# A change to a kernel

A Trainium2 kernel in raw Bass. Each change is traced through the code before it is run; then its result is given, and at the end why.

## The inputs

From the reference program:

~~~python
D_MODEL = 1024
BATCH = 1
SEQ = 512
DEPTH = 1
GRID_W = 64
CTX_LEN = 256
MIX_WIDTH = D_MODEL
HG_WIDTH = MIX_WIDTH // 2
HG_HEADS = 4
HG_KDIM = 128
HG_KEYS = HG_HEADS * HG_KDIM
HG_VDIM = HG_WIDTH // HG_HEADS
SC_WIDTH = MIX_WIDTH - HG_WIDTH
CONV_W = 3
CHUNK = 32
N_EXPERTS = 16
EC_CAPACITY = 2
EXPERT_DFF = 2 * D_MODEL
N_MOD = 6
EPS = 1e-6
IN_COLS = 3 * HG_KEYS + 2 * HG_WIDTH + 3 * SC_WIDTH
PLE_DIM = 256
NSA_HEADS = 8
NSA_GROUPS = 2
NSA_HPG = NSA_HEADS // NSA_GROUPS
HEAD_DIM = 64
CMP_LEN = 32
CMP_STRIDE = 16
CMP_HIDDEN = 256
SEL_LEN = 64
SEL_TOP = 16
WINDOW = 512
Q_BLOCK = 128
FORCE_SCORE = 1e4
CONV_CH = 512
CONV_WIDTH = 31
D_FF = 2816
FFN_CONV_WIDTH = 3
NEG = -1e30
NSA_Q = NSA_HEADS * HEAD_DIM
NSA_KV = 3 * 2 * NSA_GROUPS * HEAD_DIM
NSA_GATE = 3 * NSA_HEADS
CONV_IN = 2 * CONV_CH
MERGE = 2 * D_MODEL
N_IN = NSA_Q + NSA_KV + NSA_GATE + CONV_IN + MERGE
_drawn_inputs = setup_inputs
def setup_inputs(seed=0):
    out = dict(first_inputs(seed))
    for name, value in second_inputs(seed + 1).items():
        if name != "x":
            out[name + "_2"] = value
    return out
def setup_inputs(seed=0):
    import zlib
    import numpy as np
    out = dict(_drawn_inputs(seed))
    spreads = {}
    factors = {'ctx': 7.592,
     'c_ctx': 8.0,
     'norm_mix': 4.583,
     'norm_ffn': 7.118,
     'hg_norm': 8.0,
     'g_mix_2': 2.791,
     'cmp_pos_k_2': 24.063,
     'cmp_pos_v_2': 22.939,
     'conv_b_2': 4.027,
     'conv_ln_g_2': 2.899,
     'conv_ln_b_2': 8.0,
     'b_conv_out_2': 4.956,
     'ffn_conv_b_2': 4.112,
     'g_ple_2': 27.463}
    for name, (base, spread) in spreads.items():
        noise = np.random.default_rng([zlib.crc32(name.encode()), seed]).standard_normal(out[name].shape)
        drawn = base * np.exp(spread * noise) if base else spread * noise
        out[name] = jnp.asarray(drawn.astype(out[name].dtype))
    for name, factor in factors.items():
        out[name] = (out[name] * factor).astype(out[name].dtype)
    return out
~~~

## The kernel

This version passes the check below. Parts that the changes do not touch are left out, as marked.

~~~python
from contextlib import ExitStack
import concourse.bass as bass
from concourse import mybir
# ... lines 4 to 9 stand in the diff
P = 128
T = 512
D = 1024
# ... lines 13 to 19 stand in the diff
    "pe_pre", "pe_ada", "pe_proj", "pe_scores", "pe_scan", "pe_inter", "pe_fill", "pe_mix", "pe_route", "pe_gather",
    "pe_up", "pe_down", "pe_comb", "pe_sq", "pe_z", "pe_cmp", "pe_att", "pe_val", "pe_mrg", "pe_ffn", "pe_ple", "pe_fin",
    "consts", "stage0", "cp0", "acc", "a_pre", "v_pre", "adatmp", "adaT", "uh", "hx", "ul_v",
    "a_proj", "v_proj", "a_gla", "v_gla", "state", "a_fill", "v_fill", "g_y",
    "a_mix", "v_mix", "xt", "sq", "sqs", "wsq", "a_route", "v_route", "pe_back", "xt_back", "v_gather", "a_up", "v_up", "hT", "ys",
    "a_fin1", "v_fin1", "v_norm", "u2h", "u2l_v", "a_z", "v_z", "taps", "a_cmp", "v_cmp", "a_att", "v_att", "g_att",
    "turned_a", "turned_v", "oh", "ol", "a_mrg", "v_mrg", "a_ffn", "v_ffn", "gh", "gl_v",
    "a_ple", "v_ple", "a_fin", "v_fin",
)
class Dry:
    def __getattr__(self, name):
        return self
    def __call__(self, *a, **k):
        return self
def build_program(nc, I, out):
    ctx = ExitStack()
    with ctx:
        s = {n: ctx.enter_context(nc.semaphore("s_" + n)) for n in DMA_SEMS + SEMS}
        at, bank_of, count = {}, {}, {}
        def up(ins, name, *key):
            ins.then_inc(s[name], 1)
            count[name] = at[(name, *key)] = at[name] = count.get(name, 0) + 1
        def so_far(name):
            return count.get(name, 0)
        def val(name, *key):
            return at.get((name, *key) if key else name, 1) if counting else at[(name, *key) if key else name]
        NW = 53200
        M = 24832
# ... lines 48 to 53 left out
        low, high = lay("low", 0, M, F32), lay("high", M, NW - M, F32)
        banks = [ctx.enter_context(nc.psum_tensor(f"bank{i}", [P, 512], F32)) for i in range(8)]
        cursor = [0]
        rounded, full = {}, {}
        def mem(n, at_=None):
            if at_ is None:
                at_ = cursor[0]
                cursor[0] += n
            assert at_ + n <= NW, (at_, n)
            assert at_ + n <= M or at_ >= M
            return low[:, at_:at_ + n] if at_ < M else high[:, at_ - M:at_ - M + n]
# ... lines 65 to 76 left out
        slot_at = [SLOT * i for i in range(4)]
        cursor[0] = 4 * SLOT
        ident = mem(128)
        onesD = mem(128)
        onesC = mem(128)
        ones256 = mem(256)
        epst = mem(1)
        blkmask = [mem(128) for _ in range(2)]
        resets = mem(T)
        iota1 = mem(64)
        causal = mem(T)
        cmask = v3(mem(4 * 32), 4)
        sel = mem(2)
        PT = v3(mem(5 * 128), 5)
        adaT = mem(96).rearrange("p (t r) -> p t r", r=2)
        mod = v3(mem(3 * 8), 3)
        small = mem(600)
        gainrow = mem(128)
# ... lines 95 to 100 stand in the diff
        assert cursor[0] <= M and NW - M >= 28128, (cursor[0], M)
        xtok = v3(mem(4 * D, M), 4)
        xn = v3(mem(4 * D, M + 4096), 4)
        ctok = v3(mem(2 * D, M + 8192), 2)
        stage = v3(mem(5 * 128, M + 11264), 5)
        adatmp = [mem(512, M + 27136 + 512 * i) for i in range(2)]
        UH, UL = v3(memR(4096, M + 14336), 8), v3(memR(4096, XT_AT), 8)
        HCH, HCL = v3(memR(2048, M + 18432), 8), v3(memR(2048, M + 12288), 8)
        HF = XT
        CF = v3(own(2048, M + 12288), 8)
        gA, gB, gD, gE = (v3(own(2048, M + 2048 * i), 4) for i in range(4))
        qT = v3(mem(2048, M + 8192), 4)
        vtok = v3(mem(2048, M + 10240), 4)
        gtok = v3(mem(2048, M + 12288), 4)
        S0 = mem(1024, M + 20480).rearrange("p (d h v) -> p d h v", d=2, h=4)
        U = v3(mem(2048, M + 21504), 4)
        Sring = mem(3584, M + 23552).rearrange("p (r h v) -> p r h v", r=7, h=4)
        scT = [mem(512, M + 27136 + 512 * i) for i in range(2)]
# ... lines 119 to 122 left out
        gK = [gA, U]
        u, ymix = v3(mem(2048, M + 18432), 4), gA
        YH = [memR(512, M + a_) for a_ in (18640, 19152, 19664, 18128)]
        YL = v3(memR(2048, M), 4)
        xres = v3(mem(4 * D, M + 8192), 4)
        MH, ML = v3(memR(2048, M + 14336), 4), v3(memR(2048, M + 4096), 4)
        osb, osq = gE, v3(mem(2048, M + 2048), 4)
        sq1 = [mem(512, M + 6144), mem(512, M + 6656)]
        sums = mem(512, M + 4096)[0:64, :]
        WRm = v3(mem(256, M + 2048), 8)
        wk = [mem(512, M + a_)[0:16, :] for a_ in (4608, 7168)]
        aff = v3(mem(64, M + 15872), 4)
        slotT = v3(mem(64, M + 15936), 4)
        H2 = v3(mem(4096, M), 4)
        xsT = [v3(mem(1024, M + 4096 + 1024 * i), 8) for i in range(2)]
        Sp = [v3(mem(512, M + 6144 + 512 * i), 4) for i in range(2)]
        Sg = v3(mem(512, M + 7168), 4)
# ... lines 140 to 145 stand in the diff
        turn_of = list(range(8))
        SLOT_OF, FILLED, BEFORE, held = {}, {}, {}, {}
        for n in range(NBLK):
            if n in (2, 7):
                continue
            if n == 41:
                turn_of.remove(7)
            if n in (49, 55, 61):
                turn_of[0], turn_of[1] = turn_of[1], turn_of[0]
            i = SLOT_OF[n] = turn_of[0]
            turn_of = turn_of[1:] + [i]
            BEFORE[n] = held.get(i)
            FILLED[n] = FILLED.get(held.get(i), 0) + 1
            held[i] = n
        ys = mem(1024, M + 12800)
        stm = v3(mem(2048, M + 13824), 4)
        sq2 = [mem(512, M + 24704), mem(512, M + 25216)]
        sum2, wsum2 = mem(512, M + 25728), mem(512, M + 26240)
        roots = mem(512, M + 26752)[0:64, :]
        eps12, nfw = small[0:64, 594:595], small[:, 528:536]
        ss, dec = small[:, 48:54], small[:, 54:118].rearrange("p (h n) -> p h n", h=4)
        last, ssq, red = small[:, 118:122], small[:, 122:138], small[:, 138:142]
        lb, oml, noml = small[:, 0:8], small[:, 8:16], small[:, 16:24]
        lbm, lb0, lb1 = small[:, 24:32], small[:, 32:40], small[:, 40:48]
        top = small[0:16, 144:208]
        msrc, mT, mperm = small[:, 272:288], small[0:16, 288:416], small[:, 540:556]
        U2H, U2L = v3(memR(4096, M), 8), v3(memR(4096, M + 4096), 8)
        r1, rr = mem(512, M + 12416), mem(512, M + 19584)
        gain12, rtok, brow = small[:, 560:568], small[:, 568:572], small[:, 576:592]
        roott, rootd = small[:, 595:599], v3(resets, 4)
# ... lines 176 to 192 left out
        KC = v3(small[:, 208:272], 2)
        VC = v3(small[:, 400:528], 2)
        st = [small[:, 24 * i:24 * i + 24] for i in range(4)]
        mx, sm = small[:, 96:128], small[:, 144:176]
        rt, nrt = small[:, 572:576], small[:, 536:540]
# ... lines 198 to 210 left out
        ptok = v3(mem(4 * 256, M + 27136), 4)
# ... lines 212 to 216 left out
        rfin = small[:, 96:100]
        col, fill_at, rows0, rows1 = {}, [0] * 5, [], []
        def lrows(name, src, n, tile):
# ... lines 220 to 222 left out
            (rows1 if tile else rows0).append((stage[r0:r0 + n, tile, :], src))
            col[name] = PT[:, tile, r0:r0 + n]
        R = "(r c) -> r c"
# ... lines 226 to 257 left out
        def rows(w, r0, nk):
            def parts(slot):
                dst = slot[:, 0:nk * D].rearrange("p (k n) -> p k n", k=nk)
# ... lines 261 to 267 left out
        def w1parts(w1):
            return lambda slot: [(slot.rearrange("p (m n) -> p m n", m=16), w1[0].rearrange("(m p) n -> p m n", p=P))]
# ... lines 270 to 295 left out
        chunks += [(quartered(cols(win2, 1816, 512)), 4096, True), (cols(win2, 1304, 512), 4096, True),
# ... lines 297 to 300 left out
                   (rows(I["w_conv_out_2"][0], 0, 4), 4096, True), (cols(I["w_out_2"][0], 0, 512), 4096, True),
# ... lines 302 to 325 left out
        PH, PL = (v3(memR(1024, slot_at[2 * pair[PLE] + i] + 2048), 2) for i in range(2))
# ... lines 327 to 329 left out
        def a_divide(a, c, pieces=range(4)):
            for i in pieces:
                if c in (ZF, CG):
                    a.wait_ge(s[f"{'zf' if c == ZF else 'cg'}{i}"], 16)
                elif i == 0:
# ... lines 335 to 362 left out
        def sync(sp):
            def load_chunk(c):
                for i, (dst, src) in enumerate(chunks[c][0](whole(c))):
                    sp.dma_start(dst, src).then_inc(s[{ZF: f"zf{i}", CG: f"cg{i}"}.get(c, f"w{pair[c]}")], 16)
# ... lines 367 to 369 left out
            for dst, src in rows0:
                sp.dma_start(dst, src).then_inc(s["rows0"], 16)
# ... lines 372 to 379 left out
            sp.dma_start(ctok, I["ctx"][0].rearrange("(t p) d -> p t d", p=P)).then_inc(s["ctx"], 16)
            for dst, src in rows1:
                sp.dma_start(dst, src).then_inc(s["rows"], 16)
# ... lines 383 to 387 left out
            ):
                sp.dma_start(dst, src).then_inc(s["small"], 16)
# ... lines 390 to 392 left out
            def ada_pieces(n0, n1):
                for n in range(n0, n1):
# ... lines 395 to 398 left out
                    elif i < 2:
                        sp.wait_ge(s["v_pre"], val("v_pre", "xn", 3))
                    elif i < 4:
                        sp.wait_ge(s["pe_ada"], val("pe_ada", 0))
                    else:
                        sp.wait_ge(s["pe_proj"], val("pe_proj", "cgate", 1, 1))
                    sp.dma_start(ada_in[i], I["w_ada"][0][128 * k:128 * k + 128, 2048 + 1024 * q:3072 + 1024 * q]
                                 ).then_inc(s[f"g{i}"], 16)
            ada_pieces(0, 12)
            for c in range(2, N1 - 1):
                sp.wait_ge(s[freed(c - 2)[0]], val(*freed(c - 2)))
                load_chunk(c)
                if c < 5:
                    ada_pieces(*((12, 16), (16, 26), (26, 32))[c - 2])
            sp.wait_ge(s[freed(N1 - 3)[0]], val(*freed(N1 - 3)))
            load_chunk(N1 - 1)
            sp.wait_ge(s["pe_inter"], val("pe_inter", 1, 3))
            sp.wait_ge(s["a_fill"], val("a_fill"))
            sp.wait_ge(s["v_fill"], val("v_fill"))
            sp.wait_ge(s["g_y"], val("g_y"))
# ... lines 419 to 424 stand in the diff
                    k = r % 8 // 2
                    src = I["w_up" if r > 7 else "w_gate"][0, e][256 * k:256 * k + 256, :]
                    src = src.rearrange("(p r) n -> p (r n)", p=P)
                else:
                    k = (r - 16) // 2
                    src = I["w_down"][0, e][512 * k:512 * k + 512, :].rearrange("(p r) n -> p (r n)", p=P)
                if n == 2:
                    sp.wait_ge(s["v_mix"], val("v_mix", "on", 3))
                    sp.wait_ge(s["pe_mix"], val("pe_mix", "xr", 3, 1))
                    sp.dma_start(once_x, src).then_inc(s["mx"], 16)
                    continue
                if n == 7:
                    sp.dma_start(once_y, src[:, 0:3072]).then_inc(s["my"], 16)
                    sp.dma_start(once_z, src[:, 3072:4096]).then_inc(s["my"], 16)
                    continue
                i = SLOT_OF[n]
                if BEFORE[n] is not None:
                    used = moe_used(BEFORE[n])
                    sp.wait_ge(s[used[0]], val(*used))
                elif n == 9:
                    sp.wait_ge(s["pe_route"], val("pe_route", "h2", 3, 1))
                elif n == 3:
                    sp.wait_ge(s["pe_mix"], val("pe_mix", "res", 3))
                elif n == 5:
# ... lines 449 to 458 left out
            for c in range(N1, NC_):
                if c < N1 + 2:
                    sp.wait_ge(s["pe_down"], val("pe_down", 7, 1 + c - N1))
                elif c != CK1 + 1:
# ... lines 463 to 466 left out
                if c == UP:
                    sp.dma_start(ptok, I["p_2"][0, 0].rearrange("(t p) d -> p t d", p=P)).then_inc(s["ptok"], 16)
# ... lines 469 to 474 left out
        def moe_used(n):
            p, r = divmod(n // 2, 12)
            return ("pe_down", p, r - 8) if r >= 8 else ("pe_up", p, r // 4, r % 4)
        def freed(c):
            fixed = {ZF: ("pe_proj", "cgate", 0, 1), VI: ("pe_proj", "vctx", 1), ZB: ("pe_proj", "sigb", 3),
                     QC: ("pe_proj", "q", 3), GC: ("pe_proj", "gtok", 3), GATEC: ("pe_fill", "c", 3),
                     VC_: ("pe_fill", "v", 3), GATEB: ("pe_fill", "b", 3), WO: ("pe_mix", "res", 3),
                     WO + 1: ("pe_mix", "res", 7), CG: ("pe_z", "cg"), CV: ("pe_z", "ci", 3), KV: ("pe_z", "ct", 0),
                     KVG: ("pe_z", "ct", 2), Q2: ("pe_z", "q2", 3), CK1: ("pe_cmp", "rows"), CK1 + 1: ("pe_cmp", "rows"),
# ... lines 484 to 493 left out
        def tensor(pe):
# ... lines 495 to 499 left out
            def take(key, *reader):
                b = turn["order"][turn["i"] % len(turn["order"])]
                turn["i"] += 1
                after(b)
                free[b], bank_of[key] = reader, b
                return banks[b]
# ... lines 506 to 532 left out
            def turn_blocks(o, blocks):
                for n, b in enumerate(blocks):
                    k, m = b.shape[0], b.shape[1]
                    ins = pe.transpose(o[:, m * n:m * n + m] if k == P else o[:, k * n:k * n + k], b, ident[0:k, 0:k])
# ... lines 537 to 551 left out
            pe.wait_ge(s["rows0"], 16 * len(rows0))
            pe.wait_ge(s["consts"], val("consts", "ident"))
            o = take(("pt",), "v_pre", "pt")
            up(pe.transpose(o[:, 0:128], stage[:, 0, :], ident), "pe_pre", "pt")
# ... lines 556 to 564 left out
            def ada_turned(c, *bs):
                o = claim(bs[0], ("adaT", c), "adaT", c) if bs else take(("adaT", c), "adaT", c)
                pe.wait_ge(s["adatmp"], val("adatmp", c))
                pe.wait_ge(s["consts"], val("consts", "sel"))
# ... lines 569 to 571 left out
                up(ins, "pe_ada", "T", c)
# ... lines 573 to 587 left out
            def ctx_gate(c, d):
                wh, wl = tiles(c, 8)
                for h2 in range(2):
                    o = take(("cg", d, h2), "a_proj", "cg", d, h2)
                    pe.wait_ge(s["v_proj"], val("v_proj", "hc"))
                    for hh in range(2):
                        z = slice(256 * h2 + 128 * hh, 256 * h2 + 128 * hh + 128)
# ... lines 595 to 598 left out
                    up(ins, "pe_proj", "cgate", d, h2)
# ... lines 600 to 627 left out
            up(ins, "pe_proj", "zf")
# ... lines 629 to 635 left out
            pe.wait_ge(s["rows"], 16 * len(rows1))
# ... lines 637 to 659 left out
            def ada_rest():
                o = take(("adaR",), "adaT", "rest")
                pe.wait_ge(s["consts"], val("consts", "ones256"))
# ... lines 663 to 764 left out
            for t in range(4):
                pe.wait_ge(s[f"x{t // 2}"], 32)
                for half in range(2):
                    o = take(("xr", t, half), "a_mix", "xr", t, half)
                    up(turn_blocks(o, [xres[:, t, 512 * half + 128 * j:512 * half + 128 * j + 128] for j in range(4)]),
                       "pe_mix", "xr", t, half)
# ... lines 771 to 774 left out
            pe.wait_ge(s["small"], 64)
# ... lines 776 to 781 left out
            up(pe.transpose(o[0:16, 0:128], msrc, ident), "pe_route", "mt")
# ... lines 783 to 788 left out
            def mod_columns():
                o = take(("mp",), "v_route", "mp")
                pe.wait_ge(s["v_route"], val("v_route", "mT"))
                for h in range(2):
                    for r in range(2):
                        ins = pe.matmul(o[64 * h:64 * h + 64, 16 * r:16 * r + 16], mT[:, r::2], ident[0:16, 0:16],
# ... lines 795 to 806 left out
            def token_rows(t, half, js=range(4)):
                if js[0] == 0:
                    take(("h2", t, half), "a_route", "h2", t, half)
                o = banks[bank_of["h2", t, half]]
                for j in js:
                    ins = pe.transpose(o[:, 128 * j:128 * j + 128], XT[:, 4 * half + j, 128 * t:128 * t + 128], ident)
                if js[-1] == 3:
                    up(ins, "pe_route", "h2", t, half)
            o = take(("aff",), "v_route", "affl")
            pe.wait_ge(s["v_route"], val("v_route", "lg"))
            for t in range(4):
                ins = pe.transpose(o[:, 64 * t:64 * t + 64], sums[:, 128 * t:128 * t + 128], ident[0:64, 0:64])
# ... lines 819 to 823 left out
            for t in range(4):
                ins = pe.transpose(o[0:16, 128 * t:128 * t + 128], aff[:, t, :], ident)
            up(ins, "pe_route", "affT")
            for r in range(2, 8):
                t, half = divmod(r, 2)
                for step, js in (("max", (0, 1)), ("rep", (2, 3))):
                    pe.wait_ge(s["v_route"], val("v_route", step, r))
                    token_rows(t, half, js)
            for name, src in (("hit", wk[0]), ("place", wk[1])):
                o = take((name,), "v_route", "slotT")
                pe.wait_ge(s["v_route"], val("v_route", name))
                for t in range(4):
                    ins = pe.transpose(o[:, 16 * t:16 * t + 16], src[:, 128 * t:128 * t + 128], ident[0:16, 0:16])
                up(ins, "pe_route", name)
            def gather(p, k):
                i = p % 2
                o = take(("xs", p, k), "v_gather", "xs", p, k)[:, 0:128]
                pe.wait_ge(s["v_gather"], val("v_gather", "sp", p))
                for t in range(4):
                    pe.wait_ge(s["a_route"], val("a_route", "h2", t, k // 4))
# ... lines 844 to 849 stand in the diff
                pe.wait_ge(s["v_gather"], val("v_gather", "sg", p))
                up(turn_blocks(o, [Sg[:, t, :] for t in range(4)]), "pe_gather", "sgT", p)
            def combine(p, d):
                o = take(("cb", p, d), "xt", "moe", p, d)
                if p == 7 and d > 3:
                    pe.wait_ge(s["v_fin1"], val("v_fin1", "ys"))
                else:
                    pe.wait_ge(s["ys"], val("ys", p, 1 if p < 7 else 0 if d else "first"))
                pe.wait_ge(s["v_gather"], val("v_gather", "sgT", p))
                up(pe.matmul(o[:, :], ys[:, 128 * d:128 * d + 128], SgT[p % 2], start=True, stop=True), "pe_comb", p, d)
            def landed_block(n):
                if n == 2:
                    pe.wait_ge(s["mx"], 16)
                    return lambda c: once_x[:, c:c + 512]
                if n == 7:
                    pe.wait_ge(s["my"], 32)
                    return lambda c: once_y[:, c:c + 512] if c < 3072 else once_z[:, c - 3072:c - 2560]
                i = SLOT_OF[n]
                pe.wait_ge(s[f"m{i}"], 16 * FILLED[n])
                return lambda c: moe_slot[i][:, c:c + 512]
            def expert_up(p, kind, k, *between):
                if k == 0:
                    for fc in range(4):
                        reader = ("v_up", p, fc) if kind else ("a_up", p, fc)
                        claim(4 * kind + fc, ("up", p, kind, fc), *reader)
                ws = [landed_block(24 * p + 8 * kind + 2 * k + e) for e in range(2)]
                for r in range(2):
                    pe.wait_ge(s["v_gather"], val("v_gather", "xs", p, 2 * k + r))
                    for fc in range(4):
                        o = banks[4 * kind + fc]
                        for e in range(2):
                            ins = pe.matmul(o[64 * e:64 * e + 64, :], xsT[p % 2][:, 2 * k + r, 64 * e:64 * e + 64],
                                            ws[e](2048 * r + 512 * fc), start=k == 0 and r == 0, stop=k == 3 and r == 1)
                    if r == 0:
                        for f_, *arg in between:
                            f_(*arg)
                up(ins, "pe_up", p, kind, k)
            def turn_h(p, fc):
                o = take(("hT", p, fc), "hT", p, fc)
                pe.wait_ge(s["v_up"], val("v_up", p, fc))
                up(turn_blocks(o, [ab[:, 512 * fc + 128 * j:512 * fc + 128 * j + 128] for j in range(4)]), "pe_up", "h", p, fc)
            def turn_back(j):
                o = take(("back", j), "xt_back", j)
                pe.wait_ge(s["v_route"], val("v_route", "rootd"))
                for t in range(4):
                    ins = pe.matmul(o[:, 128 * t:128 * t + 128], H2[:, t, 128 * j:128 * j + 128], rootd[:, t, :],
                                    start=True, stop=True)
                up(ins, "pe_back", j)
            turn["order"], turn["i"] = [6, 7, 4, 5], 0
            gather(0, 0)
            gather(0, 1)
            for p in range(8):
                turn["order"], turn["i"] = [6, 7, 4, 5] if p else [4, 5, 6, 7], 0
                for k in range(4):
                    if p == 1:
                        expert_up(p, 0, k)
# ... lines 906 to 920 stand in the diff
                        expert_up(p, 1, k)
                if p == 1:
                    for j in range(8):
                        turn_back(j)
                elif p < 7:
                    gates(p + 1)
# ... lines 927 to 933 stand in the diff
                for k in range(4):
                    ws = [landed_block(24 * p + 16 + 2 * k + e) for e in range(2)]
                    pe.wait_ge(s["hT"], val("hT", p, k))
                    for r in range(4):
                        for f in range(2):
                            for e in range(2):
                                if p == 7 and f == 0 and (k, r) in ((2, 2), (3, 2), (3, 3)):
                                    pe.wait_ge(s[f"{'mg' if k == 2 else 'mh' if r == 2 else 'mq'}{e}"], 16)
                                ins = pe.matmul(o[f][64 * e:64 * e + 64, :], hT[:, 4 * k + r, 64 * e:64 * e + 64],
                                                ws[e](1024 * r + 512 * f), start=k + r == 0, stop=k == 3 and r == 3)
                    up(ins, "pe_down", p, k)
                    if p == 1:
                        combine(0, 2 * k)
                        combine(0, 2 * k + 1)
                if p == 1:
                    gates(2)
            st2 = claim(6, ("st", 2), "a_fin1", "ln")
# ... lines 951 to 975 left out
            cg = [claim(2 + j, ("cg2", j), "v_z", "cgm", j) for j in range(4)]
            wh, wl = tiles(CG, 8)
            cols4 = [slice(128 * j, 128 * j + 128) for j in range(4)]
            for k in range(8):
                pe.wait_ge(s["hi"], val("hi", CG, k // 2 if k else "first"))
                pe.wait_ge(s["u2h"], val("u2h", 1, k))
                for j, z in enumerate(cols4):
                    pe.matmul(cg[j][:, :], wh[:, k, z], U2H[:, k, :], start=k == 0, stop=False)
                pe.wait_ge(s["lo_v"], val("lo_v", CG, k // 2 if k else "first"))
                for j, z in enumerate(cols4):
                    pe.matmul(cg[j][:, :], wl[:, k, z], U2H[:, k, :], start=False, stop=False)
                pe.wait_ge(s["u2l_v"], val("u2l_v", 1, k))
                for j, z in enumerate(cols4):
                    ins = pe.matmul(cg[j][:, :], wh[:, k, z], U2L[:, k, :], start=False, stop=k == 7)
                if k < 5:
                    combine(7, k + 3)
            up(ins, "pe_z", "cg")
            two_sums()
            for j in range(4):
                if j == 1:
                    for name, row in (("rr", 0), ("r1", 32)):
                        o = take((name,), "a_fin1", name)
                        pe.wait_ge(s["a_fin1"], val("a_fin1", "root"))
                        up(pe.matmul(o[:, :], ident[row:row + 32, row:row + 1].to_broadcast([32, P]), roots[row:row + 32, :],
                                     start=True, stop=True), "pe_z", name)
                    o = claim(6, ("rt",), "v_fin1", "rt")
                    for t in range(4):
                        ins = pe.transpose(o[:, 64 * t:64 * t + 64], roots[:, 128 * t:128 * t + 128], ident[0:64, 0:64])
# ... lines 1004 to 1014 left out
            def to_tokens(i, m):
                o = take(("tk", i), "v_z", "tk", i)
                pe.wait_ge(s["a_z"], val("a_z", "ct", i))
                for t in range(4):
                    ins = pe.transpose(o[:, m * t:m * t + m], ct[i][0:m, 128 * t:128 * t + 128], ident[0:m, 0:m])
# ... lines 1020 to 1055 left out
            def hidden_rows():
                o = claim(0, ("cm",), "a_cmp", "rows")
                pe.wait_ge(s["w1"], landed[CK1 + 1])
# ... lines 1059 to 1063 left out
                up(ins, "pe_cmp", "rows")
            def hidden_turned():
                o = claim(1, ("cmT",), "a_cmp", "hid")
                pe.wait_ge(s["a_cmp"], val("a_cmp", "rows"))
# ... lines 1068 to 1112 left out
            def values(un):
# ... lines 1114 to 1118 left out
                elif i:
# ... lines 1120 to 1201 left out
            for h in range(2):
                os_ = [take(("dn", 4 * h + j), "xt", "dn", 4 * h + j) for j in range(4)]
                for i, (k0, nk) in enumerate(KD):
                    c = DN + 3 * h + i
                    wh, wl = tiles(c, nk)
                    for k in range(nk):
# ... lines 1208 to 1216 left out
                        if h and kk == 19:
                            for j in range(2):
                                o = take(("ps", j), "v_ple", "pl", j)
                                pe.wait_ge(s["ptok"], 16)
                                up(turn_blocks(o, [ptok[:, t, 128 * j:128 * j + 128] for t in range(4)]), "pe_ple", "ps", j)
# ... lines 1222 to 1235 left out
            def out_rows(half, ds):
# ... lines 1237 to 1239 left out
                for t in range(4):
# ... lines 1241 to 1243 left out
                    for d in ds:
                        ins = pe.transpose(o[:, 128 * (d % 4):128 * (d % 4) + 128], E[:, d, 128 * t:128 * t + 128], ident)
                    if ds[-1] % 4 == 3:
                        up(ins, "pe_fin", t, half)
            for j in range(4):
# ... lines 1249 to 1252 left out
                elif j == 2:
# ... lines 1254 to 1259 left out
        def scalar(a):
            def bank(*key):
                return banks[bank_of[key]] if key in bank_of else banks[0]
            def copy(o, i):
                return a.activation(o, i, ACT.Copy)
            def ada_tmp(c):
                n = ada_order.index(c)
                a.wait_ge(s["pe_ada"], val("pe_ada", c))
                if n > 1:
                    a.wait_ge(s["pe_ada"], val("pe_ada", "T", ada_order[n - 2]))
# ... lines 1270 to 1285 left out
            a.wait_ge(s["consts"], val("consts", "eps"))
            a.activation(small[:, 592:593], epst, ACT.Sqrt)
# ... lines 1288 to 1292 left out
            up(a.activation(ss[:, 0:4], ss[:, 0:4], ACT.Sqrt, bias=epst, scale=1.0 / D), "a_pre", "rs")
# ... lines 1294 to 1314 left out
            a.wait_ge(s["ctx"], 16)
# ... lines 1316 to 1321 left out
            up(a.activation(ss[:, 4:6], ss[:, 4:6], ACT.Sqrt, bias=epst, scale=1.0 / D), "a_pre", "rc")
# ... lines 1323 to 1327 left out
            def ctx_gate(d):
                for h2 in range(2):
                    a.wait_ge(s["pe_proj"], val("pe_proj", "cgate", d, h2))
                    if d:
                        a.wait_ge(s["v_proj"], val("v_proj", "s0", 0))
                    up(a.activation(cA[:, 2 * h2:2 * h2 + 2, :], v3(bank("cg", d, h2)[:, :], 2), ACT.Sigmoid),
                       "a_proj", "cg", d, h2)
                a.wait_ge(s["v_pre"], val("v_pre", "lb"))
                a.wait_ge(s["a_proj"], val("a_proj", "cg", d, 1))
# ... lines 1337 to 1367 left out
            a.wait_ge(s["pe_proj"], val("pe_proj", "zf"))
# ... lines 1369 to 1440 left out
            for t in range(4):
                for half in range(2):
                    a.wait_ge(s["pe_mix"], val("pe_mix", "xr", t, half))
                    up(copy(XT[:, 4 * half:4 * half + 4, 128 * t:128 * t + 128], v3(bank("xr", t, half)[:, :], 4)),
                       "a_mix", "xr", t, half)
# ... lines 1446 to 1448 left out
            a.activation(small[:, 592:593], epst, ACT.Sqrt)
            a.wait_ge(s["pe_route"], val("pe_route", "aff"))
            up(a.activation(roott, v3(bank("aff")[:, 0:256], 4)[:, :, 32], ACT.Sqrt, bias=epst), "a_route", "root")
            a.activation(small[:, 593:594], epst, ACT.Exp)
            a.wait_ge(s["v_route"], val("v_route", "affs"))
            up(a.activation(flat(aff), flat(aff), ACT.Exp), "a_route", "affe")
            for t in range(4):
                for half in range(2):
                    a.wait_ge(s["pe_route"], val("pe_route", "h2", t, half))
                    up(a.activation(H2[:, t, 512 * half:512 * half + 512], bank("h2", t, half)[:, :], ACT.Copy,
                                    scale=rtok[:, t:t + 1]), "a_route", "h2", t, half)
            for p in range(8):
                a.wait_ge(s["pe_up"], val("pe_up", p, 0, 3))
# ... lines 1462 to 1471 left out
                for fc in range(4):
                    a.wait_ge(s["pe_up"], val("pe_up", "h", p, fc))
# ... lines 1474 to 1491 left out
            a.activation(small[:, 592:593], epst, ACT.Ln)
# ... lines 1493 to 1503 left out
            for j in range(4):
                a.wait_ge(s["v_z"], val("v_z", "cgm", j))
                up(a.activation(CO[:, j, :], CO[:, j, :], ACT.Sigmoid), "a_z", "cg", j)
# ... lines 1507 to 1557 left out
            a.wait_ge(s["pe_cmp"], val("pe_cmp", "rows"))
            up(a.activation(hrow, bank("cm")[:, 0:256], ACT.Gelu_apprx_tanh), "a_cmp", "rows")
            for un in range(8):
# ... lines 1561 to 1564 left out
                elif un < 6:
# ... lines 1566 to 1692 left out
            a.activation(small[:, 592:593], epst, ACT.Sqrt)
# ... lines 1694 to 1701 left out
        def vector(v):
            def bank(*key):
                return banks[bank_of[key]] if key in bank_of else banks[0]
            def own_wait(name):
                v.wait_ge(s[name], max(1, so_far(name)))
# ... lines 1707 to 1726 left out
            def ada_bias(c):
                v.wait_ge(s["pe_ada"], val("pe_ada", "T", c))
# ... lines 1729 to 1849 left out
            v.wait_ge(s["consts"], val("consts", "all"))
# ... lines 1851 to 1868 left out
            v.wait_ge(s["small"], 64)
# ... lines 1870 to 1888 left out
            def gla(d):
# ... lines 1890 to 1896 left out
                mk = blkmask[d].bitcast(I32).unsqueeze(1).to_broadcast([P, 4, 128])
# ... lines 1898 to 1906 left out
                for i in range(16):
                    n = 15 - i if d else i
                    if i < 15:
# ... lines 1910 to 1914 left out
                        elif d:
# ... lines 1916 to 1962 left out
            v.wait_ge(s["a_mix"], val("a_mix", "xr", 3, 1))
# ... lines 1964 to 1991 left out
            v.wait_ge(s["a_route"], val("a_route", "root"))
# ... lines 1993 to 2003 left out
            v.wait_ge(s["a_route"], val("a_route", "affe"))
# ... lines 2005 to 2020 left out
            up(v.tensor_tensor_scan(wk[1], ones256[0:16, 0:1].to_broadcast([16, T]), wk[0], 0.0, ALU.mult, ALU.add), "v_route", "place")
# ... lines 2022 to 2026 left out
            def gather_masks(p):
                i = p % 2
                s4 = Sp[i].rearrange("p t (e s) -> p t e s", e=2)
                io = iota1.unsqueeze(1).unsqueeze(1).to_broadcast([P, 4, 2, 64])
                sl = slotT[:, :, 2 * p:2 * p + 2].unsqueeze(3).to_broadcast([P, 4, 2, 64])
                af = aff[:, :, 2 * p:2 * p + 2].unsqueeze(3).to_broadcast([P, 4, 2, 64])
                if p > 1:
                    v.wait_ge(s["pe_gather"], val("pe_gather", "sgT", p - 2))
                else:
                    v.wait_ge(s["v_route"], val("v_route", "slotT"))
                up(v.tensor_tensor(s4, io, sl, ALU.is_equal), "v_gather", "sp", p)
            def gate_mask(p):
                s4, g4 = (z.rearrange("p t (e s) -> p t e s", e=2) for z in (Sp[p % 2], Sg))
                af = aff[:, :, 2 * p:2 * p + 2].unsqueeze(3).to_broadcast([P, 4, 2, 64])
                v.wait_ge(s["v_gather"], val("v_gather", "sp", p))
                if p:
                    v.wait_ge(s["pe_gather"], val("pe_gather", "sgT", p - 1))
                up(v.tensor_tensor(g4, s4, af, ALU.mult), "v_gather", "sg", p)
            def gather(p, ks):
                if p > 1:
                    v.wait_ge(s["pe_up"], val("pe_up", p - 2, 1, 3))
                for k in ks:
                    v.wait_ge(s["pe_gather"], val("pe_gather", "xs", p, k))
                    up(v.tensor_scalar(xsT[p % 2][:, k, :], bank("xs", p, k)[:, 0:128],
                                       mperm[:, k:k + 1], mperm[:, 8 + k:9 + k], ALU.mult, ALU.add), "v_gather", "xs", p, k)
            def gates(p):
                v.wait_ge(s["pe_gather"], val("pe_gather", "sgT", p))
                if p > 1:
                    v.wait_ge(s["pe_comb"], val("pe_comb", p - 2, 7))
                up(v.tensor_copy(SgT[p % 2], bank("sgT", p)[:, :]), "v_gather", "sgT", p)
            def combine(p, ds):
                for d in ds:
                    v.wait_ge(s["pe_comb"], val("pe_comb", p, d))
                    if p == 0:
                        v.wait_ge(s["xt_back"], val("xt_back", d))
# ... lines 2062 to 2068 stand in the diff
            gate_mask(0)
            gates(0)
            up(v.tensor_tensor(gain12, col["norm_final"], col["g_mix"], ALU.mult), "v_fin1", "gain")
            up(v.tensor_tensor(nfw, col["norm_final"], col["norm_final"], ALU.mult), "v_fin1", "nf2")
            own_wait("v_fin1")
            up(v.tensor_scalar(nfw, nfw, EPS, 1.0 / D, ALU.add, ALU.mult), "v_fin1", "nfw")
            for p in range(8):
# ... lines 2076 to 2082 stand in the diff
                        gates(p + 1)
                v.wait_ge(s["pe_up"], val("pe_up", p, 1, 3))
                if p:
                    v.wait_ge(s["pe_up"], val("pe_up", "h", p - 1, 3))
                for fc in range(4):
                    v.wait_ge(s["a_up"], val("a_up", p, fc))
                    o = ab[:, 512 * fc:512 * fc + 512].rearrange("a (k p) -> a p k", k=4)
                    up(v.tensor_tensor(o, bank("up", p, 1, fc).rearrange("a (p k) -> a p k", k=4),
                                       stm[:, fc, :].rearrange("a (p k) -> a p k", k=4), ALU.mult), "v_up", p, fc)
                if p < 7:
                    gather(p + 1, range(4, 8))
                if p == 1:
                    combine(0, range(8))
                    gates(2)
            def first_rest(key, z):
                v.wait_ge(s["hi"], val("hi", CG, key))
                up(v.tensor_tensor(low_part(CG)[:, z], whole(CG)[:, z], high_part(CG)[:, z].bitcast(F32), ALU.subtract),
                   "lo_v", CG, key)
# ... lines 2101 to 2141 left out
            v.memset(small[:, 208:272], 0.0)
# ... lines 2143 to 2146 left out
            v.wait_ge(s["pe_z"], val("pe_z", "cg"))
# ... lines 2148 to 2152 left out
            def conv_taps(n):
                for _ in range(n):
# ... lines 2155 to 2159 left out
                    else:
                        k = 4 * (30 - s_) + j
                        v.wait_ge(s["taps"], val("taps", j, s_ - 1))
                        ins = v.scalar_tensor_tensor(out=CO[:, j, s_:], in0=CI[:, j, :T - s_], scalar=cw2[:, k:k + 1],
# ... lines 2164 to 2169 left out
            for j in range(4):
                v.wait_ge(s["pe_z"], val("pe_z", "ci", j))
                up(v.tensor_tensor(CI[:, j, :], bank("ci", j)[:, :], rr, ALU.mult), "v_z", "ci", j)
                v.wait_ge(s["a_z"], val("a_z", "cg", j))
# ... lines 2174 to 2397 left out
            def outer_taps(part, o, t, n):
                w0, w1_ = col["fcw01"][:, n:n + 1], col["fcw01"][:, 44 + n:45 + n]
                b = scaled_up[part]
                v.wait_ge(s["a_ffn"], val("a_ffn", part, t))
                up(v.scalar_tensor_tensor(out=o[:, 1:], in0=b[:, 0:T - 1], scalar=w1_, in1=o[:, 1:], op0=ALU.mult, op1=ALU.add),
                   "v_ffn", part, t, 1)
                own_wait("v_ffn")
                up(v.scalar_tensor_tensor(out=o[:, 2:], in0=b[:, 0:T - 2], scalar=w0, in1=o[:, 2:], op0=ALU.mult, op1=ALU.add),
# ... lines 2406 to 2464 left out
            for d in range(8):
# ... lines 2466 to 2469 left out
                elif d > 3:
# ... lines 2471 to 2490 left out
        def gpsimd(g):
            def fresh(ins, *key):
                up(ins, "consts", *key)
            def select(o, op, fill, base, pattern, mult, *key):
                g.wait_ge(s["consts"], max(1, so_far("consts")))
                fresh(g.affine_select(out=o, in_=o, compare_op=op, fill=fill, base=base, pattern=pattern,
                                      channel_multiplier=mult), *key)
            fresh(g.memset(ident, 0.0), "id0")
            select(ident, ALU.not_equal, 1.0, 0, [[-1, 128]], 1, "ident")
            fresh(g.memset(epst, EPS), "eps")
            fresh(g.memset(sel, 0.0), "sel0")
            for q in range(4):
                select(sel, ALU.not_equal, 1.0, -32 * q, [[-1, 2]], 1, "sel")
            fresh(g.memset(onesD, 1.0 / D), "onesD")
            fresh(g.memset(onesC, 1.0 / 512), "onesC")
            fresh(g.memset(ones256, 1.0), "ones256")
            for m in blkmask:
                fresh(g.memset(m, 0.0), "blk")
            for m in blkmask:
                for c in range(4):
                    if c == 0:
                        g.wait_ge(s["consts"], max(1, so_far("consts")))
                    fresh(g.memset(m[32 * c:32 * c + 32, 32 * c:32 * c + 32], 1.0), "blk1")
            select(blkmask[0], ALU.is_ge, 0.0, 0, [[1, 128]], -1, "lower")
            select(blkmask[1], ALU.is_ge, 0.0, 0, [[-1, 128]], 1, "upper")
            fresh(g.memset(resets, 1.0), "rs1")
            g.wait_ge(s["consts"], max(1, so_far("consts")))
            fresh(g.memset(resets.rearrange("p (n c) -> p n c", c=32)[:, :, 0:1], 0.0), "rs0")
            fresh(g.memset(causal, 0.0), "causal0")
            select(causal[:, 384:512], ALU.is_ge, NEG, 0, [[-1, 128]], 1, "causal")
            fresh(g.memset(flat(cmask), 0.0), "cmask0")
            for t in range(4):
                select(cmask[:, t, :], ALU.is_ge, NEG, 128 * t - 31, [[-16, 32]], 1, "cmask")
            g.wait_ge(s["consts"], max(1, so_far("consts")))
# ... lines 2525 to 2534 stand in the diff
                g.wait_ge(s["v_att"], val("v_att", "ri", un, g_))
                if un == 0:
                    g.wait_ge(s["a_z"], val("a_z", "gt"))
                for t in range(4):
                    o = Pb[:, 1280 * g_ + off[t]:1280 * g_ + off[t] + 128 * (t + 1)]
                    j, gi = 4 * g_ + t, 8 * (1 + br) + 4 * g_ + i
                    up(g.tensor_scalar(o, o, ri[:, j:j + 1], GT[:, t, gi:gi + 1], ALU.mult, ALU.mult), "g_att", un, g_, t)
            for un in range(8):
                weights(un, 0)
                weights(un, 1)
        FTS = {2: [mem(512, M + 20096), mem(512, M + 20608)]}
        counting = True
        for program in (tensor, scalar, vector, gpsimd):
            program(Dry())
        count.clear()
        counting = False
        block = ctx.enter_context(nc.Block())
# ... lines 2552 to 2556 left out
_INS = ["x", "c", "ctx", "c_ctx", "w_ada", "b_ada", "norm_mix", "norm_ffn", "w_in", "lb_logits", "hg_norm", "conv_w",
# ... lines 2558 to 2561 left out
def kernel(**inputs):
# ... lines 2563 to 2568 left out
    for name in _INS:
        a = _np.ascontiguousarray(inputs[name])
        arrays[f"in_{name}_dram"] = a
        aps[name] = nc.dram_tensor(f"in_{name}_dram", a.shape, _mybir.dt.from_np(a.dtype), kind="ExternalInput").ap()
    out = nc.dram_tensor("out_0_dram", (1, 512, 1024), _mybir.dt.float32, kind="ExternalOutput").ap()
# ... lines 2574 to 2576 left out
~~~

## The check

Each version is built for the chip and then run in the instruction-level simulator with its race detector on. The run must end, and the outputs must be finite and agree with the reference within bounds. A version can fail by a data race, a semaphore race, a deadlock, NaN or inf, wrong values, a read of memory that it has not written, or a refusal by the build. The simulator fills memory that was never written with NaN and refuses most reads of bytes that still belong to an earlier tile.

## Change 1, to the kernel above

~~~diff
--- before.py
+++ after.py
@@ -4,6 +4,7 @@
 F32 = mybir.dt.float32
 F32R = mybir.dt.float32r
 I32 = mybir.dt.int32
+U32 = mybir.dt.uint32
 ALU = mybir.AluOpType
 ACT = mybir.ActivationFunctionType
 AX = mybir.AxisListType
@@ -13,7 +14,7 @@
 SLOT = 4096
 EPS = 1e-6
 NEG = -1e30
-DMA_SEMS = (*(f"g{i}" for i in range(6)), *(f"cg{i}" for i in range(4)), *(f"zf{i}" for i in range(4)), "x0", "x1", "rows0", "rows", "small", "ctx", "ada0", "ada1", "ada2", "ada3", "w0", "w1", "ptok", "out",
+DMA_SEMS = (*(f"g{i}" for i in range(6)), *(f"cg{i}" for i in range(4)), *(f"zf{i}" for i in range(4)), "x0", "x1", "rows0", "rows", "small", "ctx", "ada0", "ada1", "ada2", "ada3", "w0", "w1", "ptok", "h2d", "xr0", "xr1", "out",
             *(f"m{i}" for i in range(8)), "mx", "my", "mg0", "mg1", "mh0", "mh1", "mq0", "mq1")
 SEMS = (
     "hi", "lo_v", "pe_gla",
@@ -95,6 +96,7 @@
         WR = v3(mem(128), 8)
         W2k, W2v = v3(mem(128), 2), v3(mem(128), 2)
         CP = v3(mem(8 * 32), 8)
+        token_no, row_no = mem(8).rearrange("p (t r) -> p t r", r=2), mem(2)
         XT_AT = cursor[0]
         mem(8 * T)
         XT = v3(own(8 * T, XT_AT), 8)
@@ -140,6 +142,8 @@
         SgT = [mem(512, M + 7680 + 512 * i) for i in range(2)]
         ab = mem(2048, M + 8704)
         hT = v3(mem(2048, M + 10752), 16)
+        rows_of = [mem(1024, M + 7680), mem(1024, M + 13824)]
+        h2_dram = nc.dram_tensor("h2_rows", (T, D), F32).ap()
         NBLK = 192
         moe_slot = [own(4096, a_) for a_ in (M + 20176, M + 24272, 0, 4096, M + 16080, 8192, 12288, XT_AT)]
         once_x, once_y, once_z = own(4096, M + 8704), own(3072, M + 12800), own(1024, M + 5120)
@@ -419,6 +423,9 @@
             for i in range(2):
                 sp.dma_start(xres[:, 2 * i:2 * i + 2, :], x_v[:, 2 * i:2 * i + 2, :]).then_inc(s[f"x{i}"], 16)
             for n in range(NBLK):
+                if n == 9:
+                    sp.wait_ge(s["a_route"], val("a_route", "h2", 3, 1))
+                    sp.dma_start(h2_dram.rearrange("(t p) d -> p t d", p=P), H2).then_inc(s["h2d"], 16)
                 p, r = divmod(n, 24)
                 e = 2 * p + r % 2
                 if r < 16:
@@ -844,6 +851,17 @@
                     ins = pe.matmul(o, H2[:, t, 256 * (k // 2) + k % 2:256 * (k // 2) + 256:2], Sp[i][:, t, :],
                                     start=t == 0, stop=t == 3)
                 up(ins, "pe_gather", "xs", p, k)
+            def row_numbers():
+                o = take(("rows",), "v_gather", "rows")
+                for p in range(2):
+                    pe.wait_ge(s["v_gather"], val("v_gather", "sp", p))
+                    for t in range(4):
+                        ins = pe.matmul(o[:, 2 * p:2 * p + 2], Sp[p][:, t, :], token_no[:, t, :], start=t == 0, stop=t == 3)
+                up(ins, "pe_gather", "rows")
+            def fetched(p, k):
+                o = take(("xs", p, k), "v_gather", "xs", p, k)[:, 0:128]
+                pe.wait_ge(s[f"xr{p}"], 16)
+                up(pe.transpose(o, rows_of[p][:, 256 * (k // 2) + k % 2:256 * (k // 2) + 256:2], ident), "pe_gather", "xs", p, k)
             def gates(p):
                 i = p % 2
                 o = take(("sgT", p), "v_gather", "sgT", p)
@@ -906,15 +924,22 @@
                     elif p:
                         expert_up(p, 0, k, (combine, p - 1, 2 * k))
                         combine(p - 1, 2 * k + 1)
+                    elif k == 0:
+                        expert_up(p, 0, k, (row_numbers,))
+                        gather(p, 2)
+                        gather(p, 3)
                     elif k < 3:
                         expert_up(p, 0, k)
-                        gather(p, 2 * k + 2)
-                        gather(p, 2 * k + 3)
+                        fetched(p, 2 * k + 2)
+                        fetched(p, 2 * k + 3)
                     else:
                         expert_up(p, 0, k, (gates, p))
                 turn["order"], turn["i"] = [0, 1, 2, 3], 0
                 for k in range(4):
-                    if p < 7 and 0 < k < 3:
+                    if p == 0 and 0 < k < 3:
+                        expert_up(p, 1, k, (fetched, 1, 2 * k - 2))
+                        fetched(1, 2 * k - 1)
+                    elif p < 7 and 0 < k < 3:
                         expert_up(p, 1, k, (gather, p + 1, 2 * k - 2))
                         gather(p + 1, 2 * k - 1)
                     else:
@@ -927,7 +952,7 @@
                 turn_h(p, 0)
                 if p < 7:
                     for k in range(4, 8):
-                        gather(p + 1, k)
+                        fetched(1, k) if p == 0 else gather(p + 1, k)
                 for fc in range(1, 4):
                     turn_h(p, fc)
                 o = [claim(4 + f, ("y", p, f), *(("v_fin1", "ys") if p == 7 and f else ("ys", p, f))) for f in range(2)]
@@ -2062,7 +2087,11 @@
                     up(v.scalar_tensor_tensor(out=XT[:, d, :], in0=bank("cb", p, d)[:, :], scalar=adaT[:, 40 + d, 0:1],
                                               in1=XT[:, d, :], op0=ALU.mult, op1=ALU.add), "xt", "moe", p, d)
             gather_masks(0)
-            gather(0, range(8))
+            gather_masks(1)
+            gather(0, range(2))
+            v.wait_ge(s["pe_gather"], val("pe_gather", "rows"))
+            up(v.tensor_copy(row_no.bitcast(U32), bank("rows")[:, 0:4:2]), "v_gather", "rows")
+            gather(0, range(2, 8))
             for t in range(4):
                 ins = v.tensor_scalar(rootd[:, t, :], ident, roott[:, t:t + 1], None, ALU.mult)
             up(ins, "v_route", "rootd")
@@ -2076,7 +2105,8 @@
                 if p > 1:
                     combine(p - 1, range(8))
                 if p < 7:
-                    gather_masks(p + 1)
+                    if p:
+                        gather_masks(p + 1)
                     gate_mask(p + 1)
                     gather(p + 1, range(4))
                     if p != 1:
@@ -2525,10 +2555,20 @@
             fresh(g.memset(cmask[:, :, 31:32], NEG), "cmask1")
             fresh(g.iota(iota1.bitcast(I32), pattern=[[1, 64]], base=1, channel_multiplier=0), "iota0")
             g.wait_ge(s["consts"], max(1, so_far("consts")))
-            fresh(g.tensor_copy(iota1, iota1.bitcast(I32)), "all")
+            fresh(g.tensor_copy(iota1, iota1.bitcast(I32)), "iota1")
+            fresh(g.iota(token_no.bitcast(I32), pattern=[[128, 4], [0, 2]], base=0, channel_multiplier=1), "tokens0")
+            g.wait_ge(s["consts"], max(1, so_far("consts")))
+            fresh(g.tensor_copy(token_no, token_no.bitcast(I32)), "all")
             for j in range(4):
                 g.wait_ge(s["a_fill"], val("a_fill", "yh", j))
                 up(g.tensor_tensor(YL[:, j, :], ymix[:, j, :], YH[j].bitcast(F32), ALU.subtract), "g_y", j)
+            g.wait_ge(s["v_gather"], val("v_gather", "rows"))
+            g.wait_ge(s["h2d"], 16)
+            g.indirect_dma_start(rows_of[0], None, h2_dram, bass.IndirectOffsetOnAxis(ap=row_no.bitcast(U32)[:, 0:1], axis=0)
+                                 ).then_inc(s["xr0"], 16)
+            g.wait_ge(s["pe_up"], val("pe_up", 0, 0, 3))
+            g.indirect_dma_start(rows_of[1], None, h2_dram, bass.IndirectOffsetOnAxis(ap=row_no.bitcast(U32)[:, 1:2], axis=0)
+                                 ).then_inc(s["xr1"], 16)
             def weights(un, g_):
                 Pb, ri = scored_at(un), st[un % 4][:, 16:24]
                 i, br = un // 2, un % 2
~~~

### Trace

1. Hunks in order.
- Adds the U32 dtype name.
- Adds the DMA semaphores h2d, xr0 and xr1.
- Allocates token_no (8 words, [P,4,2]) and row_no (2 words) in low memory, ahead of XT_AT.
- Adds rows_of[0] at M+7680 and rows_of[1] at M+13824, 1024 words each, and the DRAM tensor h2_rows (512, 1024).
- SP stores H2 to DRAM before block 9.
- PE gains row_numbers and fetched(p, k).
- The PE loop for p=0 uses fetched for (0, 4..7) and for (1, 0..7).
- Vector moves gather_masks(1) earlier and writes row_no.
- Vector skips gather_masks(1) inside the p=0 trip.
- GpSimd builds token_no and issues two indirect gathers.

2. token_no. The iota pattern [[128,4],[0,2]] with channel multiplier 1 gives 128t+p, twice per t. A wait on consts stands before the conversion. Vector waits on consts "all", now the last increment. PE reads token_no after waiting for v_gather "sp", which Vector issues after `v.wait_ge(s["consts"], val("consts", "all"))`. Closed.

3. Are the row numbers right? `pe.matmul(o[:, 2 * p:2 * p + 2], Sp[p][:, t, :], token_no[:, t, :], ...)` contracts over the 128 tokens of tile t, so output partition s holds the token number of slot s. Columns 0:2 belong to p=0 and 2:4 to p=1. Both groups share a bank, and the second start clears bits only after the first group has ended, so no partial sum is lost. `bank("rows")[:, 0:4:2]` takes columns 0 and 2. VectorE reads PSUM and writes SBUF, which is legal. Numbers stay at or below 511, and capacity 512*2/16 = 64 fills each expert's 64 slots, so no index leaves the table.

4. Is Sp[1] free earlier? It is M+6656..7168, the old sq1[1], beside Sp[0] on the old sq1[0]. gather_masks(1) waits for slotT, which lies behind the routing chain through "affl", and that chain consumed the sums. once_z occupies M+5120..6144 and does not touch it. Closed as far as printed.

5. PSUM turns. gather(0,0) and gather(0,1) take banks 6 and 7. The p=0 order then restarts at [4,5,6,7]: rows takes 4, xs(0,2) takes 5, xs(0,3) takes 6, fetched(0,4) takes 7, and fetched(0,5) takes 4. Each take calls after(b), and bank 4's reader is ("v_gather", "rows"). Vector serves xs 0 and 1, then rows, then xs 2 to 7, the same order as PE. No cycle arises here.

6. Can the store and fetch hang? SP at n=9 waits for a_route h2 (3,1). Scalar produces that before its expert loop, from PE transposes that precede the expert loop. Blocks 0 to 8 need no expert result: the eight first fills are n=0,1,3,4,5,6,8,9. GpSimd waits for rows and h2d >= 16, then PE waits xr0 >= 16. h2d, xr0 and xr1 each carry one DMA, so each full 16 means landed. xr1 depends on pe_up(0,0,3), which PE reaches before any fetched(1, ·). No deadlock.

7. DRAM ordering. The store writes row 128t+p from H2[p, t, :], and the gather reads behind `g.wait_ge(s["h2d"], 16)`. The layouts agree. The transpose of columns 256*(k//2)+k%2 with step 2 yields the same 128 channels by 128 slots as the former matmul. An indirect DMA belongs on GpSimd, as issued.

8. rows_of[0] is M+7680..8704, exactly SgT[0] and SgT[1], plus the head of the old xres. xres was transposed before routing. SgT[0] is first written in Vector's gates(0), after PE's sgT 0. PE issues that inside expert_up(0,0,3), after fetched(0,7) at k=2. The Trainium skill's TensorE page says matmuls complete in program order, so the reads are over. The write is ordered before those reads by xr0. Closed.

9. rows_of[1] is M+13824..14848. Two other owners cover it in the expert loop. once_y is M+12800..15872 and holds block 7, read last by expert_up(0,0,3); the fetch waits for `val("pe_up", 0, 0, 3)`, so that use is ordered. The second owner is `stm = v3(mem(2048, M + 13824), 4)`, M+13824..15872. Its fc=0 part is M+13824..14336 and fc=1 is M+14336..14848. The overlap is both parts in full.

10. Who uses stm in the p=0 trip? Scalar starts with `a.wait_ge(s["pe_up"], val("pe_up", p, 0, 3))`, for p=0 the same value that releases the second gather. Its writing lines are left out, but Vector waits for a_up(0, fc) and then reads `stm[:, fc, :]` in v_up, so a_up is the signal that stm is filled. Hence at p=0 two writers, Scalar's activations and the DMA into rows_of[1], are released by one event. Does anything order them? The gpsimd lines wait only for rows, h2d and pe_up(0,0,3), never for a_up or v_up; Scalar cannot have a wait on xr1 that predates the change, and no hunk touches Scalar. Nothing closes this.

11. The later accesses collide too. PE reads rows_of[1] for fetched(1,0..3) during expert_up(0,1,1..2), and for fetched(1,4..7) after turn_h(0,0). That turn waits for v_up(0,0), which already used stm[:,0,:]. So rows_of[1] would have to hold token rows of pair 1 while stm[:,0:2] holds the gate activations of pair 0. No timing satisfies both: whichever write comes last spoils the other's data. Values would be finite but wrong in expert 0/1 or 2/3, behind the race.

12. Remaining places. Vector's p=0 trip still has gate_mask(1), whose "sp" 1 was incremented earlier; it waits for sgT 0 before rewriting Sg. gather_masks(2) in trip p=1 waits for sgT 0, which follows row_numbers and gather(0,3), so Sp[0] is free. Nothing else stands out.

13. Weighing: the certain fault is the unordered overlap of the xr1 gather with Scalar's writes and Vector's reads of stm[:,0:2,:] at p=0. The race detector should meet it during the first pair, before outputs are compared. Wrong values would be the consequence, ranked second. The forecast is a data race.

Verdict before the run: it fails with a data race (chance of passing: 4 in 100).

### Result

The version failed with a data race.

~~~text
RaceCondition: Single-core race (core 0)
WRITE(high) without proper synchronization with prior op WRITE(high) which is Activation instruction #187, but this WRITE is only synchronized with Activation instructions through #185. The current op is SDMA packets on SWDGE queue 0 (qPoolDynamic) engines 0,1,2,3,4,5,6,7,8,9,10,11,12,13,14,15 (#1 on engine 0).
Prior Instruction I-1012 : ACT Activation out=[dt.float32@high_set+14336:[[28368, 128], [1, 512]]] in=[dt.float32@bank1_set:[[512, 128], [1, 512]], 0, 1, 0] func=ActivationFunctionType.Silu  update:S[s_a_up]++1
Current Instruction I-5149 :  PL DMACopy out=[dt.float32@high_set+13824:[[28368, 128], [1, 1024]]] in=[dt.float32@h2_rows_set:[[1024, 512], [1, 1024]], dt.uint32@low_set+20636:[[24832, 128], [1, 1]], R[Pool_last_index_5147]] queue=qPoolDynamic mode=Copy oob_is_err=True cce_op=AluOpType.bypass single_packet=False ant_dge_precooked=False  update:S[s_xr1]+=16
~~~

## Trying a fix

Trace steps 9 to 11 found this fault. Activation #187, I-1012, is the Silu from bank1 into high+14336, the fc=1 part of `stm`. I-5149, updating s_xr1, writes high+13824 for 1024 words, both first parts. A repair must give `rows_of[1]` words idle until `fetched(1, 7)`; `ys`, M+12800 to 13824, fits exactly.

~~~diff
--- before.py
+++ after.py
@@ -143,5 +143,5 @@
         ab = mem(2048, M + 8704)
         hT = v3(mem(2048, M + 10752), 16)
-        rows_of = [mem(1024, M + 7680), mem(1024, M + 13824)]
+        rows_of = [mem(1024, M + 7680), mem(1024, M + 12800)]
         h2_dram = nc.dram_tensor("h2_rows", (T, D), F32).ap()
         NBLK = 192
~~~

The gather now ends where `stm` begins. Its words also belong to `once_y`, whose last reads `pe_up` (0, 0, 3) covers, and to `ys`, whose first results need the down matmuls that PE issues after `fetched(1, 7)`. No count, bank or space total changes. The remaining risks are a left-out user of these words, a `ys` writer with a weaker wait than expected, or a second fault in the row fetch itself; all look small. Chance of passing: 89 in 100.

The patched version passed the check.

The run confirms that with `rows_of[1]` at M + 12800 no race, deadlock or wrong value is left in the simulator; the patched version was not run on a chip. The patch cures the fault by separate memory, adds no wait and gives up no part of the change. That writers of `ys` wait for the down matmuls rests on left-out lines, which the forecast grants; the pass supports it. No other printed place needs mending.

## Why change 1 failed

The deciding rule comes from the message and the addresses: two writes to the same words, one by an engine and one by a DMA that another engine issues, need a wait that orders one behind the other, and a common release gives none. Before the change, `once_y` and `stm` shared these words safely, since `val("pe_up", p, 0, 3)` at p=0 comes after the last reads of block 7. On a chip (not run) the harm is real: nothing here orders Scalar's writes and this DMA, so gate activations or token rows would be overwritten.

The trace in hindsight. The forecast was right. Steps 9 and 10 decided it, and both hold. Step 10 rested on left-out Scalar lines for the `stm` writes; the message settles that doubt.

Step 11 is thinly argued: `fetched(1, 4)` to `fetched(1, 7)` read columns 512 to 1023, which are `stm` fc=1, so `v_up` (0, 0) using fc=0 does not settle them. Its claim that no timing serves both holds better through `v_up` waiting for `pe_up` (0, 1, 3), which follows `fetched(1, 0)` and so xr1: the rows have landed before Vector reads `stm`, so Vector is right only if Scalar writes last. But `fetched(1, 1)` takes bank 1 behind its reader `a_up` (0, 1), if `after(b)`, which is left out, waits as step 5 reads it. So Scalar has written both parts before PE reads columns 512 to 1023, and PE is right only if the DMA writes last. Step 13 is wrong to call the gather unordered with Vector's reads of `stm`: the same chain through xr1 and `pe_up` (0, 1, 3) orders them behind it, and only Scalar's writes race. The wrong values it predicts were not reached by a run. In the patched version that second harm is gone with the overlap.

To carry over. When a new DMA buffer is laid over reused scratch, list every tensor whose address range meets it, and check that each conflicting read or write of those tensors is ordered either before the DMA or after its completion, and that nothing overwrites the new data before its last read. A wait that frees one former owner (here `once_y`) may be the very event that starts the next (here `stm`).
